# A change to a kernel

A Trainium2 kernel in Tile. Each change is traced through the code before it is run; then its result is given, and at the end why.

## The inputs

From the reference program:

~~~python
D_MODEL = 1024
BATCH = 1
SEQ = 512
DEPTH = 2
ATTN_HEADS_PER_GROUP = 8
ATTN_HEAD_DIM = 128
ATTN_WINDOWS = (128, 512, 2048)
ATTN_DILATIONS = (1, 4, 16)
N_ATTN_GROUPS = 3
ATTN_BLOCK = 128
ROPE_THETA = 500000.0
ROPE_DIM = ATTN_HEAD_DIM // 4
ATTN_QKV_WIDTH = N_ATTN_GROUPS * 3 * ATTN_HEADS_PER_GROUP * ATTN_HEAD_DIM
ATTN_OUT_WIDTH = ATTN_HEADS_PER_GROUP * ATTN_HEAD_DIM
SSM_EXPAND = 2
SSM_D_INNER = SSM_EXPAND * D_MODEL
SSM_HEAD_DIM = 64
SSM_HEADS = SSM_D_INNER // SSM_HEAD_DIM
SSM_STATE = 128
SSM_GROUPS = 8
SSM_CONV = 4
SSM_CHUNK = 128
SSM_CONV_DIM = SSM_D_INNER + 2 * SSM_GROUPS * SSM_STATE
SSM_IN_WIDTH = SSM_D_INNER + SSM_CONV_DIM + SSM_HEADS
D_FF = 2816
FFN_CONV = 3
NORM_EPS = 1e-5
kernel_name = "hybrid_dilated_attn_mamba2_convffn"
_drawn_inputs = setup_inputs
def setup_inputs(seed: int = 0) -> dict:
    key = jax.random.key(seed)
    ks = jax.random.split(key, 20)
    n_attn = (DEPTH + 1) // 2
    n_ssm = DEPTH // 2
    f32 = jnp.float32
    def nrm(k, shape, scale):
        return jax.random.normal(k, shape, dtype=f32) * scale
    u = jax.random.uniform(ks[7], (n_ssm, SSM_HEADS), dtype=f32)
    dt0 = jnp.exp(u * (math.log(0.1) - math.log(0.001)) + math.log(0.001))
    dt0 = jnp.maximum(dt0, 1e-4)
    dt_bias = dt0 + jnp.log(-jnp.expm1(-dt0))
    a_log = jnp.log(jax.random.uniform(ks[8], (n_ssm, SSM_HEADS), dtype=f32, minval=1.0, maxval=16.0))
    return {
        "x": nrm(ks[0], (BATCH, SEQ, D_MODEL), 1.0),
        "mix_norm_w": 1.0 + nrm(ks[1], (DEPTH, D_MODEL), 0.02),
        "attn_w_qkv": nrm(ks[2], (n_attn, D_MODEL, ATTN_QKV_WIDTH), D_MODEL ** -0.5),
        "attn_w_o": nrm(ks[3], (n_attn, ATTN_OUT_WIDTH, D_MODEL), ATTN_OUT_WIDTH ** -0.5),
        "ssm_w_in": nrm(ks[4], (n_ssm, D_MODEL, SSM_IN_WIDTH), D_MODEL ** -0.5),
        "ssm_conv_w": nrm(ks[5], (n_ssm, SSM_CONV, SSM_CONV_DIM), SSM_CONV ** -0.5),
        "ssm_conv_b": nrm(ks[6], (n_ssm, SSM_CONV_DIM), 0.01),
        "ssm_dt_bias": dt_bias,
        "ssm_a_log": a_log,
        "ssm_d": 1.0 + nrm(ks[9], (n_ssm, SSM_HEADS), 0.1),
        "ssm_norm_w": 1.0 + nrm(ks[10], (n_ssm, SSM_D_INNER), 0.02),
        "ssm_w_out": nrm(ks[11], (n_ssm, SSM_D_INNER, D_MODEL), SSM_D_INNER ** -0.5),
        "ffn_norm_w": 1.0 + nrm(ks[12], (DEPTH, D_MODEL), 0.02),
        "ffn_w_up": nrm(ks[13], (DEPTH, D_MODEL, 2 * D_FF), D_MODEL ** -0.5),
        "ffn_conv_w": nrm(ks[14], (DEPTH, FFN_CONV, 2 * D_FF), FFN_CONV ** -0.5),
        "ffn_conv_b": nrm(ks[15], (DEPTH, 2 * D_FF), 0.01),
        "ffn_w_down": nrm(ks[16], (DEPTH, D_FF, D_MODEL), D_FF ** -0.5),
        "final_norm_w": 1.0 + nrm(ks[17], (D_MODEL,), 0.02),
    }
def setup_inputs(seed=0):
    import zlib
    import numpy as np
    out = dict(_drawn_inputs(seed))
    spreads = {}
    factors = {'ssm_conv_b': 5.482, 'ssm_norm_w': 4.131, 'ffn_conv_b': 5.106, 'final_norm_w': 2.876}
    for name, (base, spread) in spreads.items():
        noise = np.random.default_rng([zlib.crc32(name.encode()), seed]).standard_normal(out[name].shape)
        drawn = base * np.exp(spread * noise) if base else spread * noise
        out[name] = __import__('jax').numpy.asarray(drawn.astype(out[name].dtype))
    for name, factor in factors.items():
        out[name] = (out[name] * factor).astype(out[name].dtype)
    return out
~~~

## The kernel

This version passes the check below.

~~~python
import math
from contextlib import ExitStack, nullcontext
import numpy as np
import concourse.bass as bass
import concourse.tile as tile
from concourse import mybir
from concourse._compat import with_exitstack
F32 = mybir.dt.float32
F32R = mybir.dt.float32r
AF = mybir.ActivationFunctionType
ALU = mybir.AluOpType
P = 128
S = 512
D = 1024
KD = D // P
DFF = 2816
NFF = DFF // P
NH = 8
NG = 3
DIL = 4
HD = 128
ROPE = 32
THETA = 500000.0
NSH = 32
NSG = 8
NCH = S // P
EPS = 1e-5
NEG = -1e30
FF_PARTS = ((0, 8), (8, 8), (16, 6))
C_MIX = 0
C_FFN = C_MIX + 2 * KD
C_FIN = C_FFN + 2 * KD
C_GN = C_FIN + KD
C_SCW = C_GN + 16
C_SCB = C_SCW + 32 * 4
C_FCW = C_SCB + 32
C_FCB = C_FCW + 2 * 44 * 3
C_DSK = C_FCB + 2 * 44
C_DTB = C_DSK + 16
C_ALG = C_DTB + NSH
C_END = C_ALG + NSH
SWAP = [(i + 16) % 32 for i in range(32)]
@with_exitstack
def trunk(ctx: ExitStack, tc: tile.TileContext, A, out):
    nc = tc.nc
    V, SC, G, T = nc.vector, nc.scalar, nc.gpsimd, nc.tensor
    dma = nc.sync.dma_start
    cp = ctx.enter_context(tc.tile_pool(name="cp", bufs=1))
    wr = ctx.enter_context(tc.tile_pool(name="wr", bufs=4))
    wh = ctx.enter_context(tc.tile_pool(name="wh", bufs=5))
    k2 = ctx.enter_context(tc.tile_pool(name="k2", bufs=2))
    sm = ctx.enter_context(tc.tile_pool(name="sm", bufs=4))
    ps = ctx.enter_context(tc.tile_pool(name="ps", bufs=3, space=bass.MemoryType.PSUM))
    att = tc.tile_pool(name="att", bufs=2)
    s3 = att.__enter__()
    def mm_bank(name):
        return ps.tile([P, 512], F32, tag="mm", name=name, bufs=3)
    def aux_bank(name):
        return ps.tile([P, 512], F32, tag="aux", name=name, bufs=3)
    def side_bank(name):
        return ps.tile([P, 512], F32, tag="side", name=name, bufs=2)
    def t2(name, tag, bufs, pool=k2, dtype=F32):
        return pool.tile([P, 512], dtype, tag=tag, name=name, bufs=bufs)
    kept = []
    def high_low(name):
        high = t2(f"{name}h", "high", 8, dtype=F32R)
        if not kept:
            k2.tile([P, 32], F32, tag="gap3", name="gap3", bufs=1)
        kept.append(name)
        return high, t2(f"{name}l", "low", 8, dtype=F32R)
    par = cp.tile([P, C_END], F32, tag="par", name="par")
    ident = cp.tile([P, P], F32, tag="ident", name="ident")
    tri = cp.tile([P, P], F32, tag="tri", name="tri")
    ones = cp.tile([P, P], F32, tag="ones", name="ones")
    mhalf = cp.tile([P, 4], F32, tag="mhalf", name="mhalf")
    rcol = cp.tile([P, 4], F32, tag="rcol", name="rcol")
    xh = [cp.tile([P, S], F32R, tag=f"xh{k}", name=f"xh{k}") for k in range(KD)]
    cp.tile([P, 32], F32, tag="gap1", name="gap1")
    xl = [cp.tile([P, S], F32R, tag=f"xl{k}", name=f"xl{k}") for k in range(KD)]
    rbc = cp.tile([P, S], F32, tag="rbc", name="rbc")
    cp.tile([P, 8], F32, tag="gap", name="gap")
    k2.tile([P, 24], F32, tag="gap2", name="gap2", bufs=1)
    dma(par[:, :C_FFN], A["par"][:, :C_FFN])
    V.memset(ones, 1.0)
    V.memset(mhalf, -0.5)
    SC.copy(rcol, mhalf)
    def col(c):
        return par[:, c : c + 1]
    def load_unit(src, name, n=1024, pieces=1, low=V, at=0):
        raw = wr.tile([P, 1024], F32, tag="raw", name=f"raw_{name}")
        hi, lo = (wh.tile([P, 1088], F32R, tag=t, name=f"{t}_{name}")[:, at : at + 1024] for t in ("hi", "lo"))
        for i in range(pieces):
            s = slice(i * n // pieces, (i + 1) * n // pieces)
            dma(raw[:, s], src[:, s])
            if i < pieces - 1:
                V.tensor_copy(hi[:, s], raw[:, s])
            else:
                SC.copy(hi[:, s], raw[:, s])
            low.tensor_tensor(lo[:, s], raw[:, s], hi.bitcast(F32)[:, s], op=ALU.subtract)
        return hi, lo
    def in_turns(ap):
        return ap.rearrange("p (a b f) -> p b a f", b=4, f=4)
    def long_product(dst, w, x, first, last):
        T.matmul(in_turns(dst), w, in_turns(x), start=first, stop=last)
    def mm3(dst, hi, lo, at, rh, rl, first, last):
        w_h = hi[:, at * P : (at + 1) * P]
        w_l = lo[:, at * P : (at + 1) * P]
        long_product(dst, w_h, rh, first, False)
        long_product(dst, w_h, rl, False, False)
        long_product(dst, w_l, rh, False, last)
    early = {}
    def project(src, name, low=V):
        if name in early:
            return early.pop(name)
        hi, lo = load_unit(src, name, low=low)
        t = mm_bank(name)
        for k in range(KD):
            mm3(t, hi, lo, k, xh[k], xl[k], k == 0, k == KD - 1)
        return t
    def norm_and_project(ssum, srcs):
        units = [(load_unit(src, name), mm_bank(name), name) for src, name in srcs]
        def part(i, ks):
            (hi, lo), t, _ = units[i]
            for k in ks:
                mm3(t, hi, lo, k, xh[k], xl[k], k == 0, k == KD - 1)
        with tc.manual_schedule(engines={mybir.EngineType.PE}):
            part(0, range(KD - 1))
            part(1, range(KD - 1))
            part(0, [KD - 1])
            part(1, [KD - 1])
            inv_rms(ssum, D, rcol)
            part(2, range(5))
            p = along_free(rcol, "rb")
            SC.copy(rbc, p)
            part(2, range(5, KD))
        for _, t, name in units:
            early[name] = t
    def prep(k, src, c_w, ssum):
        split(k, src, c_w)
        square(k, src, ssum)
    def split(k, src, c_w):
        SC.activation(xh[k], src, AF.Copy, scale=col(c_w + k))
        V.scalar_tensor_tensor(
            xl[k], src, col(c_w + k), xh[k].bitcast(F32), op0=ALU.mult, op1=ALU.subtract
        )
    def square(k, src, ssum, add=G):
        if k == 0:
            SC.activation(ssum, src, AF.Square)
        else:
            sq = t2("sq", "sq", 2)[:, : src.shape[-1]]
            SC.activation(sq, src, AF.Square)
            add.tensor_tensor(ssum, ssum, sq, op=ALU.add)
    def inv_rms(ssum, n, r, more=None, bank=aux_bank):
        p = bank("ss")
        cn = r.shape[-1]
        parts = [ssum] if more is None else [ssum, more]
        for i, part in enumerate(parts):
            for j in range(cn):
                T.matmul(
                    p[:, j : j + 1], part[:, j * P : (j + 1) * P], ones[:, 0:1], start=i == 0 and j == 0,
                    stop=i == len(parts) - 1 and j == cn - 1, skip_group_check=True,
                )
        ms = sm.tile([P, 4], F32, tag="ms", name="ms")
        mean = V.tensor_scalar(ms[:, :cn], p[:, 0:cn], 1.0 / n, EPS, op0=ALU.mult, op1=ALU.add)
        G.tensor_tensor(r, ms[:, :cn], mhalf[:, :cn], op=ALU.pow)
        return mean
    def along_free(r, name, bank=aux_bank):
        p = bank(name)
        for j in range(r.shape[-1]):
            T.matmul(
                p[:, j * P : (j + 1) * P], r[:, j : j + 1].to_broadcast([P, P]), ident,
                start=True, stop=True,
            )
        return p
    def down(n, load, ms, operand, kn, done, width=512, depth=1, late=False):
        held = []
        def finish():
            m, p, hi, lo, at = held.pop(0)
            mm3(p, hi, lo, at + kn - 1, *operand(kn - 1), kn == 1, True)
            done(m, p)
        for m in ms:
            hi, lo, at = load(m)
            p = mm_bank(f"{n}{m}")[:, :width]
            for c in range(kn - 1):
                if late and m == 2 and c == 3:
                    finish()
                    finish()
                mm3(p, hi, lo, at + c, *operand(c), c == 0, False)
            if len(held) == depth and not (late and m == 1):
                finish()
            held.append((m, p, hi, lo, at))
        while held:
            finish()
    vt = {}
    def v_steps(g, half, pieces=1):
        state = {}
        n = f"v{g}{half}"
        def load(u):
            if u not in state:
                state[u] = load_unit(A["wv"][((g - 1) * 2 + half) * 4 + u], f"{n}{u}", pieces=pieces, at=48)
            return state[u]
        def step(u, bs=(0, 1)):
            if u == 0:
                state["p"] = [mm_bank(f"{n}{j}") for j in range(3)] + [aux_bank(f"{n}3")]
            hi, lo = load(u)
            for j in range(4):
                js = slice(j * P, (j + 1) * P)
                for b in bs:
                    k = 2 * u + b
                    cs = slice(b * 512, (b + 1) * 512)
                    p = state["p"][j]
                    long_product(p, xh[k][:, js], hi[:, cs], k == 0, False)
                    long_product(p, xl[k][:, js], hi[:, cs], False, False)
                    long_product(p, xh[k][:, js], lo[:, cs], False, k == KD - 1)
            if u == 3 and bs[-1]:
                tiles = []
                for j in range(4):
                    v = t2(f"{n}_{j}", "v", 12, s3)
                    SC.activation(v, state["p"][j], AF.Copy, scale=rcol[:, j : j + 1])
                    tiles.append(v)
                vt[g, half] = tiles
        return load, [lambda *bs, u=u: step(u, *bs) for u in range(4)]
    ssum = t2("ssum", "ssum", 2)
    xps = []
    load, first = v_steps(1, 0, 2)
    warm = side_bank("warm")
    for _ in range(11):
        T.matmul(warm[:, 0:P], ones, ones, start=True, stop=True)
    with tc.manual_schedule(engines={mybir.EngineType.SP}):
        for k in range(KD):
            xp = t2(f"xp{k}", "v", 12, s3)
            dma(xp, A["xp"][k])
            split(k, xp, C_MIX)
            xps.append(xp)
            if k % 2 == 0:
                load(k // 2)
            elif k < 7:
                first[k // 2]()
        dma(ident, A["ident"])
        dma(par[:, C_FFN:], A["par"][:, C_FFN:])
    for k, xp in enumerate(xps):
        square(k, xp, ssum, V)
    load2, second = v_steps(2, 0)
    with tc.manual_schedule(engines={mybir.EngineType.PE}):
        first[3]((0,))
        with tc.manual_schedule(engines={mybir.EngineType.DVE}):
            inv_rms(ssum, D, rcol)
            load2(0)
        first[3]((1,))
        rb = along_free(rcol, "rb")
    SC.copy(rbc, rb)
    cr = t2("cr", "cr", 1, s3)
    sr = t2("sr", "sr", 1, s3)
    dma(cr, A["ropec"])
    dma(sr[0:ROPE, :], A["ropes"])
    mask = s3.tile([P, 512], F32, tag="mask", name="mask", bufs=1)
    dma(mask, A["mask"])
    V.tensor_tensor(cr, cr, rbc, op=ALU.mult)
    V.tensor_tensor(sr[0:ROPE, :], sr[0:ROPE, :], rbc[0:ROPE, :], op=ALU.mult)
    dma(tri, A["tri"])
    for f in second:
        f()
    qk, v0 = {}, {}
    def in_blocks(ap):
        return ap.rearrange("p (n r l) -> p r n l", n=4, r=DIL)
    def by_residue(ap):
        return ap.rearrange("p (r n l) -> p r n l", n=4, r=DIL)
    def qk_step(h, g, c):
        n = f"qk{h}{g}{c}"
        p = project(A["wqk"][h * 7 + 2 * g + c], n)
        t = t2(n, "qk", 10, s3)
        at, of = (in_blocks, by_residue) if g == 0 else ((lambda ap: ap),) * 2
        V.tensor_tensor(at(t), of(p), of(cr), op=ALU.mult)
        rot = t2("rot" + n, "rot", 2, s3)
        R = slice(0, ROPE)
        V.stream_shuffle(rot[R, :], p[R, :], SWAP)
        G.tensor_tensor(rot[R, :], rot[R, :], sr[R, :], op=ALU.mult)
        G.tensor_tensor(at(t)[R], at(t)[R], of(rot)[R], op=ALU.add)
        qk[h, g, c] = t
    def v0_step(h):
        n = f"v0{h}"
        p = project(A["wqk"][h * 7 + 6], n)
        t = t2("t" + n, "vt", 1, s3)
        V.tensor_tensor(in_blocks(t), by_residue(p), by_residue(rbc), op=ALU.mult)
        pv = aux_bank("pv")
        for j in range(4):
            T.transpose(pv[:, j * P : (j + 1) * P], t[:, j * P : (j + 1) * P], ident)
        v0[h] = t2(n, "v0", 2, s3)
        SC.copy(v0[h], pv)
    def qk_steps(h):
        steps = [lambda g=g, c=c: qk_step(h, g, c) for g in range(NG) for c in range(2)]
        return steps + [lambda: v0_step(h)]
    scale = HD ** -0.5
    oh, ol = [], []
    def attend(h):
        q, kk = ([qk[h, g, c] for g in range(NG)] for c in range(2))
        half = h // 4
        es = slice(h % 4 * P, (h % 4 + 1) * P)
        prs, pts = {}, {}
        own = sm.tile([P, 3, 2, 4], F32, tag="own", name="own", bufs=2)
        oth = sm.tile([P, 2, 2, 4], F32, tag="oth", name="oth", bufs=2)
        neg = sm.tile([P, 2, 4], F32, tag="neg", name="neg", bufs=2)
        def scores(i0):
            for i in (i0, i0 + 1):
                sc = side_bank("sc")
                ii = slice(i * P, (i + 1) * P)
                k0 = P if i == 0 else 0
                T.matmul(sc[:, k0:256], q[0][:, ii], kk[0][:, i * P - P + k0 : (i + 1) * P], start=True, stop=True)
                T.matmul(sc[:, 256:384], q[1][:, ii], kk[1][:, ii], start=True, stop=True)
                T.matmul(sc[:, 384:512], q[2][:, ii], kk[2][:, ii], start=True, stop=True)
                pr = t2("pr", "pr", 7, s3)
                prs[i] = pr
                for w, cs in enumerate((slice(k0, 256), slice(256, 512))):
                    V.tensor_tensor_reduce(
                        out=pr[:, cs], in0=sc[:, cs], in1=mask[:, cs], scale=1.0, scalar=NEG * 2,
                        op0=ALU.add, op1=ALU.max, accum_out=own[:, w, 0, i : i + 1],
                    )
                V.tensor_scalar(neg[:, :, i], own[:, 0:2, 0, i], -scale, None, op0=ALU.mult)
                for w, cs in enumerate((slice(k0, 256), slice(256, 512))):
                    SC.activation(
                        pr[:, cs], pr[:, cs], AF.Exp, bias=neg[:, w, i : i + 1], scale=scale,
                        accum_out=own[:, w, 1, i : i + 1],
                    )
        def join():
            V.tensor_copy(own[:, 2], own[:, 0])
            for a in range(4):
                for b in range(4):
                    V.tensor_copy(oth[32 * b : 32 * b + 32, :, :, a], own[32 * a : 32 * a + 32, 1:3, :, b])
            w = sm.tile([P, 5, 2, 4], F32, tag="join", name="join", bufs=2)
            top, ex, f = w[:, 0], w[:, 1:3], w[:, 3]
            V.tensor_tensor(top, own[:, 0:2, 0], oth[:, :, 0], op=ALU.max)
            V.tensor_tensor(ex[:, 0], own[:, 0:2, 0], top, op=ALU.subtract)
            V.tensor_tensor(ex[:, 1], oth[:, :, 0], top, op=ALU.subtract)
            SC.activation(ex, ex, AF.Exp, scale=scale)
            V.tensor_tensor(f, own[:, 0:2, 1], ex[:, 0], op=ALU.mult)
            V.tensor_tensor(top, oth[:, :, 1], ex[:, 1], op=ALU.mult)
            V.tensor_tensor(f, f, top, op=ALU.add)
            V.reciprocal(f, f)
            V.tensor_tensor(w[:, 4], ex[:, 0], f, op=ALU.mult)
            return w[:, 4]
        def by_key(i):
            k0 = P if i == 0 else 0
            pr = prs[i]
            for w, cs in enumerate((slice(k0, 256), slice(256, 512))):
                V.tensor_scalar(pr[:, cs], pr[:, cs], share[:, w, i : i + 1], None, op0=ALU.mult)
            pp = aux_bank("pp")
            for b in range(k0 // P, 4):
                T.transpose(pp[:, b * P : (b + 1) * P], pr[:, b * P : (b + 1) * P], ident)
            pt = t2("pt", "pt", 4, s3)
            SC.copy(pt[:, k0:], pp[:, k0:])
            pts[i] = pt
        def values(i):
            ii = slice(i * P, (i + 1) * P)
            for b in range(max(i - 1, 0), i + 1):
                T.matmul(
                    po[:, ii], v0[h][:, b * P : (b + 1) * P], pts[i][:, (b - i + 1) * P : (b - i + 2) * P],
                    start=b == max(i - 1, 0), stop=b == i,
                )
            for g in (1, 2):
                T.matmul(
                    pg[:, ii], vt[g, half][i][:, es],
                    pts[i][:, (g + 1) * P : (g + 2) * P], start=g == 1, stop=g == 2,
                )
        scores(0)
        yield
        scores(2)
        yield
        share = join()
        yield
        by_key(0)
        by_key(1)
        yield
        po, pg = aux_bank(f"po{h}"), aux_bank(f"pg{h}")
        values(0)
        by_key(2)
        values(1)
        by_key(3)
        yield
        values(2)
        values(3)
        o = t2(f"o{h}", "o", 1, s3)
        SC.copy(in_blocks(o), by_residue(pg))
        V.tensor_tensor(o, o, po, op=ALU.add)
        o_h, o_l = high_low(f"o{h}")
        SC.copy(o_h, o)
        V.tensor_tensor(o_l, o, o_h.bitcast(F32), op=ALU.subtract)
        oh.append(o_h)
        ol.append(o_l)
    def weave(core, shares, fill):
        cost = [getattr(f, "products", 24) for f in fill]
        done = 0
        for i in range(len(shares)):
            next(core, None)
            while done < len(fill) and sum(cost[:done]) * sum(shares) < sum(cost) * sum(shares[: i + 1]):
                fill[done]()
                done += 1
    wo_held = {}
    def wo_first(m):
        hi, lo = load_unit(A["wo"][m], f"wo{m}")
        p = mm_bank(f"wo{m}") if m < 3 or m > 4 else (aux_bank, side_bank)[m - 3](f"wo{m}")
        for h in range(NH - 1):
            mm3(p, hi, lo, h, oh[h], ol[h], h == 0, False)
        wo_held[m] = (hi, lo, p)
    for f in qk_steps(0):
        f()
    for h in range(NH):
        if h < NH - 1:
            fill = qk_steps(h + 1)
            if h == NH - 2:
                fill.pop()
        else:
            fill = qk_steps(h)[-1:] + [lambda m=m: wo_first(m) for m in range(3)]
        core = attend(h)
        weave(core, [1] * (DIL + 1), fill if h == NH - 1 else fill[:-1])
        with tc.manual_schedule(engines={mybir.EngineType.PE}):
            next(core, None)
            if h == NH - 1:
                wo_first(3)
                wo_first(4)
        if h < NH - 1:
            fill[-1]()
        if h == 3:
            for f in v_steps(1, 1)[1] + v_steps(2, 1)[1]:
                f()
    att.__exit__(None, None, None)
    lp = ctx.enter_context(tc.tile_pool(name="lp", bufs=1, reuse_waits="tile"))
    xr = [lp.tile([P, S], F32, tag=f"xr{k}", name=f"xr{k}") for k in range(KD)]
    for k in range(KD):
        dma(xr[k], A["xt"][k])
    def natural(ap):
        return ap.rearrange("p (n l r) -> p n r l", n=4, r=DIL)
    ssum = t2("ssum1", "ssum", 2)
    for m in range(KD):
        if m not in wo_held:
            wo_first(m)
        hi, lo, p = wo_held[m]
        mm3(p, hi, lo, NH - 1, oh[-1], ol[-1], False, True)
        V.tensor_tensor(
            natural(xr[m]), natural(xr[m]), p.rearrange("p (n r l) -> p n r l", n=4, r=DIL),
            op=ALU.add
        )
        prep(m, xr[m], C_FFN, ssum)
    def conv(dst, src, c_w, c_b, taps):
        SC.activation(dst, src, AF.Identity, bias=col(c_b), scale=col(c_w + taps - 1))
        for j in range(1, taps):
            V.scalar_tensor_tensor(
                dst[:, j:], src[:, : S - j], col(c_w + taps - 1 - j), dst[:, j:],
                op0=ALU.mult, op1=ALU.add,
            )
    def ffn(layer, done):
        for part, (c0, cn) in enumerate(FF_PARTS):
            gh, gl = [], []
            for c in range(c0, c0 + cn):
                ab = []
                for gu in range(2):
                    i = 2 * c + gu
                    n = f"u{layer}_{i}"
                    p = project(A["wup"][layer * 44 + i], n)
                    us = t2("us" + n, "us", 3, lp)
                    V.tensor_tensor(us, p, rbc, op=ALU.mult)
                    a = t2("a" + n, "a", 13, lp)
                    conv(a, us, C_FCW + (layer * 44 + i) * 3, C_FCB + layer * 44 + i, 3)
                    ab.append(a)
                SC.activation(ab[0], ab[0], AF.Silu)
                by = V if layer == 1 and c == NFF - 1 else G
                by.tensor_tensor(ab[1], ab[0], ab[1], op=ALU.mult)
                g_h, g_l = high_low(f"g{c}")
                SC.copy(g_h, ab[1])
                by.tensor_tensor(g_l, ab[1], g_h.bitcast(F32), op=ALU.subtract)
                gh.append(g_h)
                gl.append(g_l)
            n = cn * P
            def load(m):
                i = (layer * len(FF_PARTS) + part) * KD + m
                return (*load_unit(A["wdn"][i][:, :n], f"wd{i}", n), 0)
            def add(m, p):
                V.tensor_tensor(xr[m], xr[m], p, op=ALU.add)
                if part == len(FF_PARTS) - 1:
                    done(m)
            if layer == 1 and part == len(FF_PARTS) - 1:
                finish(load, lambda c: (gh[c], gl[c]), cn)
                return
            with tc.manual_schedule(engines={mybir.EngineType.PE}):
                down(f"wd{layer}{part}", load, range(KD), lambda c: (gh[c], gl[c]), cn, add, late=True)
    def up_first(layer):
        return [(A["wup"][layer * 44 + i], f"u{layer}_{i}") for i in range(3)]
    norm_and_project(ssum, up_first(0))
    ssum_a = t2("ssum2", "ssum", 2)
    ffn(0, lambda m: prep(m, xr[m], C_MIX + KD, ssum_a))
    norm_and_project(ssum_a, [(A["wdt"], "wdt"), (A["win"][0], "xs00"), (A["win"][2], "b0")])
    def b3(ap, n):
        return ap.unsqueeze(3).to_broadcast([ap.shape[0], ap.shape[1], ap.shape[2], n])
    c3 = lambda ap: ap.rearrange("p (c h) -> p c h", c=NCH)
    def cst(name):
        return lp.tile([P, P], F32, tag=name, name=name)
    dtt, adt, acs, dec, cdec = (cst(n) for n in ("dtt", "adt", "acs", "dec", "cdec"))
    rows = tc.dram_tile([NSH, S], F32, name="rows")
    dt3, dec3, cd3 = c3(dtt), c3(dec), c3(cdec)
    def decay_rates():
        p = project(A["wdt"], "wdt")
        draw = t2("draw", "us", 3, lp)
        V.tensor_tensor(draw[0:NSH, :], p[0:NSH, :], rbc[0:NSH, :], op=ALU.mult)
        pd = aux_bank("pd")
        for j in range(NCH):
            T.transpose(pd[:, j * NSH : (j + 1) * NSH], draw[0:NSH, j * P : (j + 1) * P], ident[0:NSH, 0:NSH])
        yield
        w = [t2("dtw", "tmp", 2, lp) for _ in range(2)]
        z, e, s1, sq1 = (w[0][:, i * P : (i + 1) * P] for i in range(4))
        po1, alg = (w[1][:, i * P : (i + 1) * P] for i in range(2))
        V.tensor_tensor(
            c3(z), c3(pd[:, 0:P]), par[:, C_DTB : C_DTB + NSH].unsqueeze(1).to_broadcast([P, NCH, NSH]),
            op=ALU.add,
        )
        V.scalar_tensor_tensor(e, z, -1.0, z, op0=ALU.mult, op1=ALU.max)
        SC.activation(e, e, AF.Exp, scale=-1.0)
        V.tensor_scalar(s1, e, 2.0, None, op0=ALU.add)
        V.reciprocal(s1, s1)
        V.tensor_tensor(s1, s1, e, op=ALU.mult)
        V.tensor_tensor(sq1, s1, s1, op=ALU.mult)
        V.tensor_scalar(po1, sq1, 1.0 / 17, None, op0=ALU.mult)
        for i in range(7, 0, -1):
            V.scalar_tensor_tensor(po1, po1, 1.0 / (2 * i + 1), sq1, op0=ALU.add, op1=ALU.mult)
        V.scalar_tensor_tensor(po1, po1, 1.0, s1, op0=ALU.add, op1=ALU.mult)
        V.tensor_scalar(z, z, 0.0, None, op0=ALU.max)
        V.scalar_tensor_tensor(dtt, po1, 2.0, z, op0=ALU.mult, op1=ALU.add)
        SC.activation(alg[:, 0:NSH], par[:, C_ALG : C_ALG + NSH], AF.Exp)
        V.scalar_tensor_tensor(
            c3(adt), c3(dtt), -1.0, alg[:, 0:NSH].unsqueeze(1).to_broadcast([P, NCH, NSH]),
            op0=ALU.mult, op1=ALU.mult,
        )
        yield
        pa = aux_bank("pa")
        T.matmul(pa[:, 0:P], tri, adt, start=True, stop=True)
        T.matmul(pa[:, P : 2 * P], ones, adt, start=True, stop=True)
        V.tensor_copy(acs, pa[:, 0:P])
        V.tensor_tensor(dec, pa[:, P : 2 * P], acs, op=ALU.subtract)
        SC.activation(dec, dec, AF.Exp)
        SC.activation(cdec, pa[:, P : 2 * P], AF.Exp)
        pr_ = aux_bank("prow")
        for c in range(NCH):
            T.matmul(pr_[0:NSH, c * P : (c + 1) * P], adt[:, c * NSH : (c + 1) * NSH], tri, start=True, stop=True)
        ar = t2("ar", "us", 3, lp)
        V.tensor_copy(ar[0:NSH, :], pr_[0:NSH, :])
        dma(rows, ar[0:NSH, :])
    latest = {}
    def queued(name):
        return tc.issue_after(latest.pop(name).ins) if name in latest else nullcontext()
    def ssm_tile(i, c_conv, name):
        p = project(A["win"][i], name, V if c_conv is not None else G)
        us = t2("us" + name, *(("a", 13) if c_conv is None else ("us", 3)), lp)
        with queued("mean"):
            V.tensor_tensor(us, p, rbc, op=ALU.mult)
        if c_conv is None:
            with queued("decay"):
                latest["gate"] = SC.activation(us, us, AF.Silu)
            return us
        a = t2("a" + name, "a", 13, lp)
        conv(a, us, C_SCW + c_conv * 4, C_SCB + c_conv, 4)
        with queued("decay"):
            SC.activation(a, a, AF.Silu)
        return a
    def project_group(g, d):
        i = 6 * g
        return [
            lambda: d.update(x0=ssm_tile(i, 2 * g, f"xs{g}0")),
            lambda: d.update(b=ssm_tile(i + 2, 16 + g, f"b{g}")),
            lambda: d.update(c=ssm_tile(i + 3, 24 + g, f"c{g}")),
            lambda: d.update(x1=ssm_tile(i + 1, 2 * g + 1, f"xs{g}1")),
            lambda: d.update(z0=ssm_tile(i + 4, None, f"z{g}0")),
            lambda: d.update(z1=ssm_tile(i + 5, None, f"z{g}1")),
        ]
    two = lambda ap: ap.rearrange("p (h e) -> p h e", h=2)
    v4 = lambda ap, n=NCH: ap.rearrange("p (c h e) -> p c h e", c=n, h=2)
    def scan_group(g, d, ys):
        bt, ct, xs = d["b"], d["c"], (d["x0"], d["x1"])
        heads = [slice(4 * g + 2 * x, 4 * g + 2 * x + 2) for x in range(2)]
        xdt, xdd, prev, ee, lm = [], [], [], [], []
        def by_token(x):
            px = aux_bank("px")
            for c in range(NCH):
                T.transpose(px[:, c * P : (c + 1) * P], xs[x][:, c * P : (c + 1) * P], ident)
            t, u = t2("xdt", "xdt", 2, lp), t2("xdd", "tmp", 2, lp)
            V.tensor_tensor(v4(t), v4(px), b3(dt3[:, :, heads[x]], 64), op=ALU.mult)
            G.tensor_tensor(
                v4(u[:, 0:384], 3), v4(t[:, 0:384], 3), b3(dec3[:, 0:3, heads[x]], 64), op=ALU.mult
            )
            xdt.append(t)
            xdd.append(u)
        def states(x):
            pst = aux_bank("pst")
            for c in range(3):
                cs = slice(c * P, (c + 1) * P)
                T.matmul(pst[:, cs], btok[:, cs], xdd[x][:, cs], start=True, stop=True)
            t = t2("prev", "prev", 2, lp)
            SC.copy(t[:, 0:P], pst[:, 0:P])
            for c in range(1, 3):
                now, was = slice(c * P, (c + 1) * P), slice((c - 1) * P, c * P)
                V.tensor_tensor(
                    two(t[:, now]), two(t[:, was]),
                    cd3[:, c, heads[x]].unsqueeze(2).to_broadcast([P, 2, 64]), op=ALU.mult,
                )
                V.tensor_tensor(t[:, now], t[:, now], pst[:, now], op=ALU.add)
            prev.append(t)
        def decays():
            for x in range(2):
                ee.append(t2("ee", "ee", 2, lp))
                for hp in range(2):
                    t = t2("lm", "lm", 4, lp)
                    dma(t, rows[heads[x].start + hp : heads[x].start + hp + 1, :].to_broadcast([P, S]))
                    lm.append(t)
            with queued("gate"):
                for i, t in enumerate(lm):
                    half = slice(i % 2 * 64, (i % 2 + 1) * 64)
                    SC.activation(ee[i // 2][half, P:512], t[half, P:512], AF.Exp)
            for i, t in enumerate(lm):
                for c in range(NCH):
                    cs = slice(c * P, (c + 1) * P)
                    at = c * NSH + heads[0].start + i
                    V.tensor_scalar(t[:, cs], t[:, cs], acs[:, at : at + 1], 0.0, op0=ALU.subtract, op1=ALU.min)
                latest["decay"] = SC.activation(t, t, AF.Exp)
        def products(x):
            py, pf = (side_bank("py"), side_bank("pf")) if x == 0 else (aux_bank("py"), aux_bank("pf"))
            for c in range(NCH):
                cs = slice(c * P, (c + 1) * P)
                for hp in (1, 0):
                    T.matmul(
                        py[hp * 64 : (hp + 1) * 64, cs],
                        xdt[x][:, c * P + hp * 64 : c * P + (hp + 1) * 64], lm[2 * x + hp][:, cs],
                        start=True, stop=True,
                    )
            def carried():
                for c in reversed(range(1, NCH)):
                    T.matmul(
                        pf[:, c * P : (c + 1) * P], prev[x][:, (c - 1) * P : c * P],
                        ct[:, c * P : (c + 1) * P], start=True, stop=True,
                    )
                return py, pf
            return carried
        def outputs(x, py, pf):
            yt = t2("yt", "yt", 2, lp)
            V.tensor_tensor(ee[x][:, P:512], ee[x][:, P:512], pf[:, P:512], op=ALU.mult)
            V.scalar_tensor_tensor(
                yt, xs[x], col(C_DSK + 2 * g + x), py, op0=ALU.mult, op1=ALU.add
            )
            V.tensor_tensor(yt[:, P:512], yt[:, P:512], ee[x][:, P:512], op=ALU.add)
            V.tensor_tensor(yt, yt, d[f"z{x}"], op=ALU.mult)
            sq = t2("gsq", "sq", 2)
            SC.activation(sq, yt, AF.Square)
            return yt, sq
        decays()
        yield
        by_token(0)
        pb = aux_bank("pb")
        for c in range(3):
            T.transpose(pb[:, c * P : (c + 1) * P], bt[:, c * P : (c + 1) * P], ident)
        btok = t2("btok", "btok", 1, lp)
        SC.copy(btok[:, 0:384], pb[:, 0:384])
        by_token(1)
        pc = side_bank("pc")
        for c in range(NCH):
            cs = slice(c * P, (c + 1) * P)
            T.matmul(pc[:, cs], bt[:, cs], ct[:, cs], start=True, stop=True)
        cb = t2("cb", "cb", 1, lp)
        V.tensor_tensor(
            cb.rearrange("p (c i) -> p c i", c=NCH), pc.rearrange("p (c i) -> p c i", c=NCH),
            tri.unsqueeze(1).to_broadcast([P, NCH, P]), op=ALU.mult,
        )
        yield
        for x in range(2):
            states(x)
        for t in lm:
            G.tensor_tensor(t, t, cb, op=ALU.mult)
        yield
        carried = [products(x) for x in range(2)]
        (y0, sq0), (y1, sq1) = (outputs(x, *banks) for x, banks in enumerate([f() for f in carried]))
        V.tensor_tensor(sq0, sq0, sq1, op=ALU.add)
        yield
        rg = sm.tile([P, 4], F32, tag="rg", name="rg")
        latest["mean"] = inv_rms(sq0, 2 * P, rg, bank=side_bank)
        yield
        prg = along_free(rg, "prg")
        for x, y in enumerate((y0, y1)):
            V.scalar_tensor_tensor(y, y, col(C_GN + 2 * g + x), prg, op0=ALU.mult, op1=ALU.mult)
            ys.append(high_low(f"y{g}{x}"))
            SC.copy(ys[-1][0], y)
        for y, (y_h, y_l) in zip((y0, y1), ys[-2:]):
            V.tensor_tensor(y_l, y, y_h.bitcast(F32), op=ALU.subtract)
    ssum_b = t2("ssum3", "ssum", 2)
    def write_groups(gs, ys):
        units = {}
        def load(i):
            if i not in units:
                units[i] = [load_unit(A["wso"][2 * g + i], f"wso{g}{i}") for g in gs]
        def step(m):
            i, at = divmod(m, 4)
            load(i)
            p = mm_bank(f"wso{gs[0]}{m}")
            n = 2 * len(gs)
            for c in range(n):
                hi, lo = units[i][c // 2]
                mm3(p, hi, lo, at * 2 + c % 2, *ys[2 * gs[0] + c], c == 0, c == n - 1)
            with queued("mean"):
                V.tensor_tensor(xr[m], xr[m], p, op=ALU.add)
            if gs[-1] == NSG - 1:
                prep(m, xr[m], C_FFN + KD, ssum_b)
        def timed(m):
            f = lambda: step(m)
            f.products = 6 * len(gs)
            return f
        return load, [timed(m) for m in range(KD)]
    ys = []
    tiles = [{} for _ in range(NSG)]
    ahead = [project_group(g, tiles[g]) for g in range(NSG)]
    w01, w23, w4, w56 = (write_groups(gs, ys)[1] for gs in ([0, 1], [2, 3], [4], [5, 6]))
    scans = [scan_group(g, tiles[g], ys) for g in range(NSG)]
    def behind(g):
        for i in range(3):
            late = g in (1, 2)
            if late and i == 2:
                next(scans[g - 1], None)
            next(scans[g])
            if g and i == (1 if late else 0) or g > 2 and i == 1:
                next(scans[g - 1], None)
            yield
    def between(g):
        if g < NSG - 1:
            x0, b, c, x1, z0, z1 = ahead[g + 1]
        if g < NSG - 3:
            after = ahead[g + 2][0]
            return [
                [[b, c], [x1, z0], [z1, after]],
                [[b, c], [x1, z0], [z1, after]],
                [[b, c], [x1, z0], [z1, after, *w01[:2]]],
                [[b, w01[2], c], [x1, w01[3], z0], [z1, after, *w01[4:6]]],
                [[b, w01[6], c], [x1, w01[7], z0], [z1, after, *w23[:2]]],
            ][g]
        if g == NSG - 3:
            return [b, w23[2], c], [x1, w23[3], z0], [z1, *w23[4:6]]
        if g == NSG - 2:
            return [x0, b], [c, x1], [z0, *w23[6:]]
        return [*w4[:4], ahead[g][5]], [*w4[4:], *w56[:2]], w56[2:4]
    def groups():
        decays = decay_rates()
        next(decays)
        for i, f in enumerate(ahead[0]):
            f()
            if i == 1:
                next(decays)
        next(decays, None)
        ahead[1][0]()
        next(scans[0])
        for g in range(NSG):
            for i, (_, fill) in enumerate(zip(behind(g), between(g))):
                for j, f in enumerate(fill):
                    f()
                    if i == 2 and j == 0 and g < NSG - 1:
                        next(scans[g + 1])
    def last_rows():
        scan = scans[-1]
        load7, w7 = write_groups([7], ys)
        next(scan)
        w56[4]()
        load7(0)
        load7(1)
        units = []
        def unit(i):
            name = f"u1_{i}"
            units.append((
                load_unit(A["wup"][44 + i], name), side_bank(name) if i in (1, 2) else mm_bank(name), name
            ))
        def part(i, *ks):
            if i == len(units):
                unit(i)
            (hi, lo), t, _ = units[i]
            for k in ks:
                mm3(t, hi, lo, k, xh[k], xl[k], k == 0, k == KD - 1)
        unit(0)
        with tc.manual_schedule(engines={mybir.EngineType.DVE, mybir.EngineType.Activation}):
            next(scan, None)
            for m in range(5, KD):
                w56[m]()
        for m in range(5):
            w7[m]()
        part(0, 0)
        w7[5]()
        part(0, 1)
        part(1, 0)
        w7[6]()
        part(0, 2)
        part(1, 1)
        part(2, 0)
        w7[7]()
        for k in range(3, KD + 2):
            for i in range(3):
                if k - i < 5:
                    part(i, k - i)
        for k in range(5, KD):
            for i in range(3):
                part(i, k)
        inv_rms(ssum_b, D, rcol)
        part(3, *range(4))
        p = along_free(rcol, "rb")
        SC.copy(rbc, p)
        part(3, *range(4, KD))
        for _, t, name in units:
            early[name] = t
    with tc.manual_schedule(engines={mybir.EngineType.PE}):
        groups()
        last_rows()
    def finish(load, operand, cn):
        for hf in range(2):
            ts = slice(hf * 256, (hf + 1) * 256)
            ssum = t2(f"ssum4{hf}", "ssum", 2)[:, 0:256]
            last = {}
            def add(m, p):
                x = xr[m][:, ts]
                V.tensor_tensor(x, x, p, op=ALU.add)
                if m < KD - 1:
                    square(m, x, ssum)
                else:
                    last["sq"] = t2("sq", "sq", 2)[:, 0:256]
                    SC.activation(last["sq"], x, AF.Square)
                w = t2(f"xw{m}", "a", 13, lp)[:, 0:256]
                SC.activation(w, x, AF.Copy, scale=col(C_FIN + m))
                last[m] = w
            down(f"wz{hf}", load, range(KD), lambda c: [t[:, ts] for t in operand(c)], cn, add, 256, 2 - hf)
            rc = sm.tile([P, 2], F32, tag="rc", name="rc", bufs=2)
            inv_rms(ssum, D, rc, last["sq"])
            p = along_free(rc, "rb")[:, 0:256]
            SC.copy(rbc[:, ts], p)
            for k in range(0, KD, 2):
                ot = t2("ot", "high", 8)
                for i in range(2):
                    o = ot[:, i * 256 : (i + 1) * 256]
                    if k + i in (1, 4, 7):
                        G.tensor_tensor(o, last[k + i], rbc[:, ts], op=ALU.mult)
                    else:
                        V.tensor_tensor(o, last[k + i], p, op=ALU.mult)
                queue = nc.sync if k % 4 == 0 else nc.scalar
                queue.dma_start(out[k : k + 2, :, ts].rearrange("k p t -> p k t"), ot.rearrange("p (k t) -> p k t", k=2))
    ffn(1, None)
def _constants():
    f = np.float32
    t = (np.arange(S).reshape(P, DIL).T).reshape(-1)
    half = ROPE // 2
    inv = (f(THETA) ** (-np.arange(0, ROPE, 2, dtype=f) / f(ROPE))).astype(f)
    ang = (t.astype(f)[:, None] * inv[None, :]).astype(f)
    c, s = np.cos(ang).T.astype(f), np.sin(ang).T.astype(f)
    ropec = np.ones((P, S), f)
    ropec[:half], ropec[half:ROPE] = c, c
    ropes = np.concatenate([-s, s], 0).astype(f)
    l = np.arange(P)
    here = l % 32 * DIL + l // 32
    mask = np.full((P, 512), NEG, f)
    for b in range(2):
        d = here[:, None] - (here[None, :] + (b - 1) * P)
        mask[:, b * P : (b + 1) * P][(d >= 0) & (d <= 128)] = 0
    d = l[:, None] - l[None, :]
    mask[:, 256:384][d >= 0] = 0
    mask[:, 384:512][(d >= 0) & (d % 4 == 0)] = 0
    tri = (l[:, None] <= l[None, :]).astype(f)
    return {
        "ropec": ropec, "ropes": ropes, "mask": mask, "ident": np.eye(P, dtype=f),
        "tri": tri,
    }
def _cols(a):
    return np.asarray(a).reshape(-1, P).T
def _layout(i):
    a = {k: np.asarray(v) for k, v in i.items()}
    f = np.float32
    xt = a["x"].reshape(S, D).T
    xp = xt.reshape(D, P, DIL).transpose(0, 2, 1).reshape(KD, P, S)
    w = {"xt": xt.reshape(KD, P, S), "xp": xp}
    qkv = a["attn_w_qkv"][0].reshape(KD, P, NG, 3, NH, HD)
    qk = qkv[:, :, :, :2].transpose(4, 2, 3, 1, 0, 5).reshape(NH, 6, P, D)
    v0 = qkv[:, :, 0, 2].transpose(2, 1, 0, 3).reshape(NH, 1, P, D)
    w["wqk"] = np.concatenate([qk, v0], 1).reshape(56, P, D)
    w["wv"] = (
        qkv[:, :, 1:, 2].reshape(4, 2, P, 2, 2, 512).transpose(3, 4, 0, 2, 1, 5).reshape(16, P, D)
    )
    w["wo"] = a["attn_w_o"][0].reshape(NH, P, KD, P).transpose(2, 1, 0, 3).reshape(KD, P, D)
    w["wup"] = (
        a["ffn_w_up"].reshape(2, KD, P, 2, NFF, P).transpose(0, 4, 3, 2, 1, 5).reshape(88, P, D)
    )
    dn = a["ffn_w_down"].reshape(2, NFF, P, KD, P)
    wdn = np.zeros((2, len(FF_PARTS), KD, P, 8, P), f)
    for part, (c0, cn) in enumerate(FF_PARTS):
        wdn[:, part, :, :, :cn] = dn[:, c0 : c0 + cn].transpose(0, 3, 2, 1, 4)
    w["wdn"] = wdn.reshape(-1, P, 1024)
    win = a["ssm_w_in"][0]
    tiles = win[:, : 48 * P].reshape(KD, P, 48, P).transpose(2, 1, 0, 3).reshape(48, P, D)
    order = []
    for g in range(NSG):
        order += [16 + 2 * g, 17 + 2 * g, 32 + g, 40 + g, 2 * g, 2 * g + 1]
    w["win"] = tiles[order]
    wdt = np.zeros((KD, P, P), f)
    wdt[:, :, :NSH] = win[:, 48 * P :].reshape(KD, P, NSH)
    w["wdt"] = wdt.transpose(1, 0, 2).reshape(P, D)
    w["wso"] = (
        a["ssm_w_out"][0].reshape(NSG, 2, P, 2, 4, P).transpose(0, 3, 2, 4, 1, 5).reshape(16, P, D)
    )
    par = np.zeros((P, C_END), f)
    par[:, C_MIX:C_FFN] = _cols(a["mix_norm_w"])
    par[:, C_FFN:C_FIN] = _cols(a["ffn_norm_w"])
    par[:, C_FIN:C_GN] = _cols(a["final_norm_w"])
    par[:, C_GN:C_SCW] = _cols(a["ssm_norm_w"])
    par[:, C_SCW:C_SCB] = a["ssm_conv_w"][0].reshape(4, 32, P).transpose(2, 1, 0).reshape(P, -1)
    par[:, C_SCB:C_FCW] = _cols(a["ssm_conv_b"])
    fo = lambda t: t.reshape(t.shape[:-1] + (2, NFF, P))
    par[:, C_FCW:C_FCB] = fo(a["ffn_conv_w"]).transpose(4, 0, 3, 2, 1).reshape(P, -1)
    par[:, C_FCB:C_DSK] = fo(a["ffn_conv_b"]).transpose(3, 0, 2, 1).reshape(P, -1)
    par[:, C_DSK:C_DTB] = _cols(np.repeat(a["ssm_d"][0], 64))
    par[:, C_DTB:C_ALG] = a["ssm_dt_bias"]
    par[:, C_ALG:C_END] = a["ssm_a_log"]
    w["par"] = par
    return w
def kernel(**inputs):
    import concourse.bacc as bacc
    from concourse.bass_utils import run_bass_kernel_spmd
    arrays = {**_layout(inputs), **_constants()}
    nc = bacc.Bacc("TRN2", target_bir_lowering=False, num_devices=1, dynamic_dma_scratch_size=1024)
    feed, aps = {}, {}
    for name, a in arrays.items():
        a = np.ascontiguousarray(a)
        feed[f"in_{name}"] = a
        aps[name] = nc.dram_tensor(f"in_{name}", a.shape, mybir.dt.from_np(a.dtype), kind="ExternalInput").ap()
    out = nc.dram_tensor("out", (KD, P, S), F32, kind="ExternalOutput").ap()
    with tile.TileContext(nc, schedule_with_timeline_sim=True) as tc:
        trunk(tc, aps, out)
    r = run_bass_kernel_spmd(nc, [feed], core_ids=[0])
    return np.ascontiguousarray(np.asarray(r.results[0]["out"]).reshape(D, S).T).reshape(1, S, D)
~~~

## The check

Each version is built for the chip and then run in the instruction-level simulator with its race detector on. The run must end, and the outputs must be finite and agree with the reference within bounds. A version can fail by a data race, a semaphore race, a deadlock, NaN or inf, wrong values, a read of memory that it has not written, or a refusal by the build. The simulator fills memory that was never written with NaN and refuses most reads of bytes that still belong to an earlier tile. Tile gives a tile its slot at its first write; tiles of one tag take their slots in the order in which the code first writes them, while other ready work may be reordered; a deadlock over slots is found when the kernel is built.

## Change 1, to the kernel above

~~~diff
--- before.py
+++ after.py
@@ -118,11 +118,14 @@
             mm3(t, hi, lo, k, xh[k], xl[k], k == 0, k == KD - 1)
         return t
     def norm_and_project(ssum, srcs):
-        units = [(load_unit(src, name), mm_bank(name), name) for src, name in srcs]
+        units = [(load_steps() if name == "wdt" else load_unit(src, name), mm_bank(name), name) for src, name in srcs]
         def part(i, ks):
-            (hi, lo), t, _ = units[i]
+            (hi, lo), t, name = units[i]
             for k in ks:
-                mm3(t, hi, lo, k, xh[k], xl[k], k == 0, k == KD - 1)
+                if name == "wdt":
+                    steps_products(t, hi, k)
+                else:
+                    mm3(t, hi, lo, k, xh[k], xl[k], k == 0, k == KD - 1)
         with tc.manual_schedule(engines={mybir.EngineType.PE}):
             part(0, range(KD - 1))
             part(1, range(KD - 1))
@@ -135,6 +138,18 @@
             part(2, range(5, KD))
         for _, t, name in units:
             early[name] = t
+    def load_steps():
+        raw = wr.tile([P, 1024], F32, tag="raw", name="raw_wdt")[:, : KD * NSH]
+        both = wh.tile([P, 1088], F32R, tag="hi", name="hi_wdt")[:, : 2 * KD * NSH]
+        dma(raw, A["wdt"])
+        raw3, both4 = raw.rearrange("p (k h) -> p k h", k=KD), both.rearrange("p (k b h) -> p k b h", k=KD, b=2)
+        SC.copy(both4[:, :, 0], raw3)
+        V.tensor_tensor(both4[:, :, 1], raw3, both4[:, :, 0].bitcast(F32), op=ALU.subtract)
+        return both, None
+    def steps_products(dst, both, k):
+        w = both[:, k * 2 * NSH : (k + 1) * 2 * NSH]
+        long_product(dst[0 : 2 * NSH, :], w, xh[k], k == 0, False)
+        long_product(dst[0 : 2 * NSH, :], w, xl[k], False, k == KD - 1)
     def prep(k, src, c_w, ssum):
         split(k, src, c_w)
         square(k, src, ssum)
@@ -487,7 +502,7 @@
     norm_and_project(ssum, up_first(0))
     ssum_a = t2("ssum2", "ssum", 2)
     ffn(0, lambda m: prep(m, xr[m], C_MIX + KD, ssum_a))
-    norm_and_project(ssum_a, [(A["wdt"], "wdt"), (A["win"][0], "xs00"), (A["win"][2], "b0")])
+    norm_and_project(ssum_a, [(A["win"][0], "xs00"), (A["wdt"], "wdt"), (A["win"][2], "b0")])
     def b3(ap, n):
         return ap.unsqueeze(3).to_broadcast([ap.shape[0], ap.shape[1], ap.shape[2], n])
     c3 = lambda ap: ap.rearrange("p (c h) -> p c h", c=NCH)
@@ -495,14 +510,19 @@
         return lp.tile([P, P], F32, tag=name, name=name)
     dtt, adt, acs, dec, cdec = (cst(n) for n in ("dtt", "adt", "acs", "dec", "cdec"))
     rows = tc.dram_tile([NSH, S], F32, name="rows")
-    dt3, dec3, cd3 = c3(dtt), c3(dec), c3(cdec)
+    dt3, dec3 = c3(dtt), c3(dec)
     def decay_rates():
-        p = project(A["wdt"], "wdt")
+        p = early.pop("wdt")
         draw = t2("draw", "us", 3, lp)
-        V.tensor_tensor(draw[0:NSH, :], p[0:NSH, :], rbc[0:NSH, :], op=ALU.mult)
+        R = slice(0, 2 * NSH)
+        V.tensor_tensor(draw[R, :], p[R, :], rbc[R, :], op=ALU.mult)
+        both = t2("both", "tmp", 2, lp)[R, 0:NSH]
+        V.tensor_tensor(both, ident[R, 0:NSH], ident[R, NSH : 2 * NSH], op=ALU.add)
         pd = aux_bank("pd")
         for j in range(NCH):
-            T.transpose(pd[:, j * NSH : (j + 1) * NSH], draw[0:NSH, j * P : (j + 1) * P], ident[0:NSH, 0:NSH])
+            T.matmul(
+                pd[:, j * NSH : (j + 1) * NSH], draw[R, j * P : (j + 1) * P], both, start=True, stop=True
+            )
         yield
         w = [t2("dtw", "tmp", 2, lp) for _ in range(2)]
         z, e, s1, sq1 = (w[0][:, i * P : (i + 1) * P] for i in range(4))
@@ -569,7 +589,6 @@
             lambda: d.update(z0=ssm_tile(i + 4, None, f"z{g}0")),
             lambda: d.update(z1=ssm_tile(i + 5, None, f"z{g}1")),
         ]
-    two = lambda ap: ap.rearrange("p (h e) -> p h e", h=2)
     v4 = lambda ap, n=NCH: ap.rearrange("p (c h e) -> p c h e", c=n, h=2)
     def scan_group(g, d, ys):
         bt, ct, xs = d["b"], d["c"], (d["x0"], d["x1"])
@@ -595,11 +614,12 @@
             SC.copy(t[:, 0:P], pst[:, 0:P])
             for c in range(1, 3):
                 now, was = slice(c * P, (c + 1) * P), slice((c - 1) * P, c * P)
-                V.tensor_tensor(
-                    two(t[:, now]), two(t[:, was]),
-                    cd3[:, c, heads[x]].unsqueeze(2).to_broadcast([P, 2, 64]), op=ALU.mult,
-                )
-                V.tensor_tensor(t[:, now], t[:, now], pst[:, now], op=ALU.add)
+                for hp in range(2):
+                    h, at = slice(hp * 64, (hp + 1) * 64), c * NSH + heads[x].start + hp
+                    V.scalar_tensor_tensor(
+                        t[:, now][:, h], t[:, was][:, h], cdec[:, at : at + 1], pst[:, now][:, h],
+                        op0=ALU.mult, op1=ALU.add,
+                    )
             prev.append(t)
         def decays():
             for x in range(2):
@@ -616,8 +636,8 @@
                 for c in range(NCH):
                     cs = slice(c * P, (c + 1) * P)
                     at = c * NSH + heads[0].start + i
-                    V.tensor_scalar(t[:, cs], t[:, cs], acs[:, at : at + 1], 0.0, op0=ALU.subtract, op1=ALU.min)
-                latest["decay"] = SC.activation(t, t, AF.Exp)
+                    SC.activation(t[:, cs], t[:, cs], AF.Relu, bias=acs[:, at : at + 1], scale=-1.0)
+                latest["decay"] = SC.activation(t, t, AF.Exp, scale=-1.0)
         def products(x):
             py, pf = (side_bank("py"), side_bank("pf")) if x == 0 else (aux_bank("py"), aux_bank("pf"))
             for c in range(NCH):
@@ -893,9 +913,7 @@
     for g in range(NSG):
         order += [16 + 2 * g, 17 + 2 * g, 32 + g, 40 + g, 2 * g, 2 * g + 1]
     w["win"] = tiles[order]
-    wdt = np.zeros((KD, P, P), f)
-    wdt[:, :, :NSH] = win[:, 48 * P :].reshape(KD, P, NSH)
-    w["wdt"] = wdt.transpose(1, 0, 2).reshape(P, D)
+    w["wdt"] = win[:, 48 * P :].reshape(KD, P, NSH).transpose(1, 0, 2).reshape(P, KD * NSH)
     w["wso"] = (
         a["ssm_w_out"][0].reshape(NSG, 2, P, 2, 4, P).transpose(0, 3, 2, 4, 1, 5).reshape(16, P, D)
     )
~~~

### Trace

1. Hunks in order.
 - `norm_and_project`: the unit named "wdt" is loaded by `load_steps()` and multiplied by `steps_products`; other units keep `mm3`. Touches tags "raw", "hi", "mm".
 - `load_steps`, `steps_products`: new. One "raw" tile, one "hi" tile, no "lo" tile; output rows 0:64 of an "mm" bank.
 - The second call's order becomes xs00, wdt, b0.
 - `cd3` is removed, and `two` later.
 - `decay_rates`: `early.pop("wdt")`, 64 rows instead of 32, a new "tmp" tile `both`, four matmuls instead of four transposes into `pd`.
 - `states`: a multiply and an add become two `scalar_tensor_tensor` per chunk.
 - `decays`: a VectorE subtract/min becomes a ScalarE Relu, then Exp with scale -1.
 - `_layout`: `w["wdt"]` becomes [128, 256].

2. Layout against load. `win[:, 48 * P :]` has 6176 - 6144 = 32 columns. `reshape(KD, P, NSH).transpose(1, 0, 2)` gives [128, 8, 32], flattened to [128, 256] with column k*32+h. `raw[..., : KD * NSH]` is [128, 256], so the DMA shapes agree. `raw3` is [128, 8, 32]. `both` is [128, 512]; with k=8 and b=2, h comes out as 32, so `both4[:, :, 0]` is [128, 8, 32] with row pitch 64. The slice 512 fits the 1088-wide tile.

3. Is every byte of `both` written before the PE reads it? `SC.copy(both4[:, :, 0], raw3)` fills columns k*64..k*64+31, and the VectorE subtract fills k*64+32..k*64+63. For k=0 the weight slice is 0:64, for k=4 it is 256:320, for k=7 it is 448:512. All are covered. Both writers have F32R outputs, as the old `hi`/`lo` did. The subtract reads two SBUF tensors that both start at partition 0, so the Trainium skill's hang condition for inputs in different quadrants is not met.

4. Does skipping "lo" upset the rotation? "hi" and "lo" are separate tags of five slots; a tag holds its own slots, and nothing pairs them by index. `lo` is returned as None, and `part` never touches it on the "wdt" branch.

5. Products. `dst[0 : 2 * NSH, :]` is [64, 512]; `in_turns` gives 64 x 4 x 32 x 4, and the moving operand gets the same reorder over 128 partitions. Weight [128, 64] gives M=64. Rows 0:32 hold hi·(xh+xl), rows 32:64 hold lo·(xh+xl). `start` is true only for k=0 with xh; the second k=0 product has start False. `stop` falls on k=7 with xl. The Trainium skill says a first matmul clears bits over the bank in the quadrants written, here quadrants 0 and 1, exactly the rows accumulated later. The interleaved `part(0, ...)` works in another bank, so it clears nothing here.

6. Order of the "mm" tiles: `part(0, range(7))` writes xs00, then `part(1, ...)` wdt, then `part(2, ...)` b0; three banks for three tiles. `groups()` reads wdt first, then xs00, then b0, then asks for c0's bank. Could c0 wait for ever? Each of the three tiles is released by one VectorE product with `rbc`, and none of those depends on c0. `rbc` is written inside `norm_and_project` from `along_free`, ahead of `part(2, range(5, KD))`. No cycle appears. All three names are popped: "wdt" in `decay_rates`, "xs00" and "b0" by `project`.

7. `decay_rates`. `p[R, :]` with R = 0:64 reads only rows the matmuls wrote, so stale rows 64:128 of the bank are untouched. `draw[R, :]` is written over all 512 columns. `both` = ident[0:64, 0:32] + ident[0:64, 32:64], which is 1 at (r, r) for r<32 and at (r, r-32) for r≥32. The matmul has stationary [64, 128] and moving [64, 32]: `pd[tok, h] = draw[h, tok] + draw[32 + h, tok]`, the sum of high and low parts. For j=3 the output is 96:128, matching `pd[:, 0:P]` read later. Each of the four matmuls has `start=True` on the same bank; the bit clear leaves data alone and nothing accumulates, so the earlier columns survive. All four use the same rows 0:64, so no two row tiles write the bank at once.

8. Slots of "tmp": two. `both` takes one, `w[0]` the other at the write of `z`; `w[1]` is first written at `po1`, which needs `both` released. The four `pd` matmuls release it, and `z` itself already reads `pd`, so by then those matmuls are done. The matmuls need only `draw`, `both` and an aux bank. `xdd` comes afterwards, once `w` has died. No wait loop.

9. Removed names: `cd3` and `two` occur in the printed code only in the replaced lines of `states`. Their removal leaves no dangling use.

10. `states`. `at = c * NSH + heads[x].start + hp`; for g=7, x=1, c=2 this is 64+30+hp = 94, 95, the same elements as `cd3[:, c, heads[x]]`. Result: t_was · cdec + pst. in0 and the pointer scalar are in SBUF, in1 in PSUM, so there is one PSUM tensor input, which the Trainium skill allows. For c=1 `was` is 0:128, written by `SC.copy`; for c=2 it is 128:256, written by both halves of c=1. The `pst` columns 0:384 are all written by the three matmuls. Same-engine dependence through t is tracked by tile accesses.

11. `decays`. Relu gives max(acs - t, 0); Exp with scale -1 gives exp(min(t - acs, 0)), the old value. The bias is a [128, 1] fp32 SBUF column, legal for an activation. Masked entries have acs < t in sign terms on the other side; either way the argument of Exp is ≤ 0, so nothing overflows. The `ee` activations read t before the Relu overwrites it, both in code order on ScalarE with a tracked write-after-read. For i=0..3 and c=0..3 the slices cover all 512 columns before the whole-tile Exp. The Trainium skill says relu sits in every table set, and the loads are placed before activations that need one.

12. Could the moved work close a cycle with `queued`? `latest["decay"]` is still a ScalarE instruction, so the edges still land on ScalarE Silus that follow in code. The Relus need `acs`, the `rows` DMA and, for the overwrite of t, the `ee` activations before them, and carry no `queued` edge themselves. Every new edge points backward in code order, and the VectorE hop was removed rather than added. `lm` has four slots, as before.

13. Weighing. Indices, accumulation flags, slot order and operand placement all close. The riskiest new access is the 64-row read `p[R, :]` from a bank only half written; `long_product(dst[0 : 2 * NSH, :], ...)` writes just those rows over all columns. The remaining doubt lies in unseen builder checks on the 64-column float32r product and in slot scheduling. The forecast is a pass.

Verdict before the run: it passes the check (chance of passing: 87 in 100).

### Result

The version passed the check.

## Why change 1 passed

A near version produced NaN or inf:

~~~text
NonfiniteError: dt.float32@lm_9892_set:[[512, 128], [1, 128]]_acted has 2775 nonfinite elements, 16.937255859375%
~~~

From that version to this one:

~~~diff
--- before.py
+++ after.py
@@ -509,5 +509,5 @@
     def cst(name):
         return lp.tile([P, P], F32, tag=name, name=name)
-    dtt, adt, nacs, dec, cdec = (cst(n) for n in ("dtt", "adt", "nacs", "dec", "cdec"))
+    dtt, adt, acs, dec, cdec = (cst(n) for n in ("dtt", "adt", "acs", "dec", "cdec"))
     rows = tc.dram_tile([NSH, S], F32, name="rows")
     dt3, dec3 = c3(dtt), c3(dec)
@@ -553,6 +553,6 @@
         T.matmul(pa[:, 0:P], tri, adt, start=True, stop=True)
         T.matmul(pa[:, P : 2 * P], ones, adt, start=True, stop=True)
-        V.tensor_scalar(nacs, pa[:, 0:P], -1.0, None, op0=ALU.mult)
-        V.tensor_tensor(dec, pa[:, P : 2 * P], nacs, op=ALU.add)
+        V.tensor_copy(acs, pa[:, 0:P])
+        V.tensor_tensor(dec, pa[:, P : 2 * P], acs, op=ALU.subtract)
         SC.activation(dec, dec, AF.Exp)
         SC.activation(cdec, pa[:, P : 2 * P], AF.Exp)
@@ -637,5 +637,6 @@
                     cs = slice(c * P, (c + 1) * P)
                     at = c * NSH + heads[0].start + i
-                    latest["decay"] = SC.activation(t[:, cs], t[:, cs], AF.Exp, bias=nacs[:, at : at + 1])
+                    SC.activation(t[:, cs], t[:, cs], AF.Relu, bias=acs[:, at : at + 1], scale=-1.0)
+                latest["decay"] = SC.activation(t, t, AF.Exp, scale=-1.0)
         def products(x):
             py, pf = (side_bank("py"), side_bank("pf")) if x == 0 else (aux_bank("py"), aux_bank("pf"))
@@ -689,5 +690,5 @@
             states(x)
         for t in lm:
-            V.scalar_tensor_tensor(t, t, 1.0, cb, op0=ALU.min, op1=ALU.mult)
+            G.tensor_tensor(t, t, cb, op=ALU.mult)
         yield
         carried = [products(x) for x in range(2)]
~~~

The easiest break is the decay matrix in `decays`. `rows` and `acs` both hold the running sum of negative `adt`. An entry whose row time is earlier than its partition's token has t above acs, and t - acs grows with the decay between them. Those entries are later zeroed by `cb`, which carries `tri`, but they are computed first.

`SC.activation(t[:, cs], t[:, cs], AF.Relu, bias=acs[:, at : at + 1], scale=-1.0)` gives max(acs - t, 0), so those entries become 0. `AF.Exp, scale=-1.0` then never sees a positive argument, and its result is at most 1.

The near version ran `AF.Exp, bias=nacs[:, at : at + 1]` with no clamp before it. Its message names an `lm` tile in a [512, 128] by [1, 128] view, one 128-column chunk, with 2775 nonfinite elements, 16.94 percent of 16384. That is fewer than the 8128 entries off one side of the diagonal, as expected if only large gaps overflow. Its `op0=ALU.min` with 1.0 came after the Exp, too late for the check on the written tile.

The rule is from the message: a nonfinite result of an activation fails, even one later capped. The other changed pieces also hold: `dst[0 : 2 * NSH, :]` writes every row that `p[R, :]` reads, and `both` sums high and low.

The trace in hindsight. The forecast was right. Step 11 decided it: the Relu makes the Exp argument non-positive, "so nothing overflows". Its phrase on masked entries is unclear, but its conclusion holds, and it did not name the unclamped Exp as the danger.

Recounted: `both` is 512 columns, k=7 takes 448:512, `pd` ends at 96:128, and `at` is 94 and 95 for g=7, x=1, c=2. All agree. 

The pass settles the doubts left in step 13, the builder's handling of the 64-column float32r product and the slot schedule, for this build and the simulator only. Behaviour on a chip was not run.

To carry over. When the clamp of a masked decay exponential moves to another engine, check that it still comes before the Exp, because a mask or a min applied afterwards does not keep the intermediate finite.
